# A change to a kernel

A Trainium2 kernel in Tile. Each change is traced through the code before it is run; then its result is given, and at the end why.

## The inputs

From the reference program:

~~~python
D_MODEL = 1024
BATCH = 1
SEQ = 512
DEPTH = 2
CHUNK = 64
Q_BLOCK = 128
PLE_DIM = 256
RMS_EPS = 1e-6
SSM_GROUP_CH = 16
SSM_GROUPS = 16
SSM_WIDTH = SSM_GROUPS * SSM_GROUP_CH
SSM_STATE = 64
FOX_HEADS = 4
FOX_HEAD_DIM = 64
MLA_HEADS = 4
MLA_NOPE_DIM = 64
MLA_ROPE_DIM = 32
MLA_V_DIM = 64
MLA_Q_LORA = 192
MLA_KV_LORA = 128
ROPE_BASE = 10000.0
CHK_HEADS = 4
CHK_HEAD_DIM = 64
LEFT_CHUNKS = 8
REL_CLIP = 256
N_BRANCHES = 4
BRANCH_WIDTH = 256
IN_SIZES = (SSM_WIDTH,
            FOX_HEADS * FOX_HEAD_DIM, FOX_HEADS * FOX_HEAD_DIM, FOX_HEADS * FOX_HEAD_DIM, FOX_HEADS,
            MLA_Q_LORA, MLA_KV_LORA, MLA_ROPE_DIM,
            CHK_HEADS * CHK_HEAD_DIM, CHK_HEADS * CHK_HEAD_DIM, CHK_HEADS * CHK_HEAD_DIM)
D_IN = sum(IN_SIZES)
D_FF = 2816
N_EXPERTS = 8
TOP_K = 2
D_FF_EXPERT = 1408
MOE_BLOCK = 256
N_DENSE = (DEPTH + 1) // 2
N_MOE = DEPTH // 2
kernel_name = "hybrid_streaming_encoder_block"
~~~

The reference program's inputs, by name, type and shape:

~~~text
x: float32 [1, 512, 1024]
p: float32 [2, 1, 512, 256]
positions: int32 [1, 512]
w_in: float32 [2, 1024, 2148]
ssm_a_re: float32 [2, 16, 64]
ssm_a_im: float32 [2, 16, 64]
ssm_log_dt: float32 [2, 16]
ssm_b_re: float32 [2, 16, 64, 16]
ssm_b_im: float32 [2, 16, 64, 16]
ssm_c_re: float32 [2, 16, 16, 64]
ssm_c_im: float32 [2, 16, 16, 64]
ssm_d: float32 [2, 16, 16]
ssm_w_glu: float32 [2, 256, 256]
fox_b_f: float32 [2, 4]
mla_g_q: float32 [2, 192]
mla_w_uq: float32 [2, 192, 384]
mla_g_kv: float32 [2, 128]
mla_w_ukv: float32 [2, 128, 512]
chk_rel_bias: float32 [2, 4, 513]
w_branch: float32 [2, 4, 256, 1024]
w_gate: float32 [2, 4, 1024, 1024]
b_gate: float32 [2, 4, 1024]
w_o: float32 [2, 1024, 1024]
g_mix: float32 [2, 1024]
g_ffn: float32 [2, 1024]
ffn_w1: float32 [1, 1024, 2816]
ffn_w3: float32 [1, 1024, 2816]
ffn_w2: float32 [1, 2816, 1024]
moe_w_router: float32 [1, 1024, 8]
moe_b_router: float32 [1, 8]
moe_w1: float32 [1, 8, 1024, 1408]
moe_w3: float32 [1, 8, 1024, 1408]
moe_w2: float32 [1, 8, 1408, 1024]
g_ple: float32 [2, 1024]
ple_w_gate: float32 [2, 1024, 1024]
ple_w_up: float32 [2, 256, 1024]
g_final: float32 [1024]
~~~

## The kernel

This version passes the check below. Parts that the changes do not touch are left out, as marked.

~~~python
import math
from contextlib import ExitStack, nullcontext
from types import SimpleNamespace
import numpy as np
import concourse.bass as bass
import concourse.tile as tile
from concourse import mybir
from concourse._compat import with_exitstack
F = mybir.dt.float32
FR = mybir.dt.float32r
BF = mybir.dt.bfloat16
I32 = mybir.dt.int32
AF = mybir.ActivationFunctionType
OP = mybir.AluOpType
# ... lines 15 to 17 left out
D = 1024
S = 512
NT = 4
NK = 8
LAYERS = 2
FF = 2816
FE = 1408
NE = 8
EPS = 1e-6
NEG = -1.0e30
TWO_PI = 2.0 * math.pi
C1 = 6.28125
C2 = float(np.float32(np.floor((TWO_PI - C1) * 2.0 ** 19) / 2.0 ** 19))
C3 = TWO_PI - C1 - C2
MAGIC = 12582912.0
PI_LO = 3.1415925
FCH = [(0, 512), (512, 512), (1024, 384)]
NX = 6
NR = NE * 192 + NX * 128
@with_exitstack
def trunk(ctx, tc, I, out, dbg=None):
    nc = tc.nc
    act = nc.scalar.activation
    tt = nc.vector.tensor_tensor
    ts = nc.vector.tensor_scalar
    stt = nc.vector.scalar_tensor_tensor
    gts = nc.gpsimd.tensor_scalar
    gtt = nc.gpsimd.tensor_tensor
    mm = nc.tensor.matmul
    def new_pool(name, bufs=1, space=None, side="left"):
        if space is None:
            return tc.tile_pool(name=name, bufs=bufs, side=side, reuse_waits="tile")
        return tc.tile_pool(name=name, bufs=bufs, space=space)
    def pool(name, bufs, space=None):
        return ctx.enter_context(new_pool(name, bufs, space))
    const = pool("const", 1)
    stat = pool("stat", 1)
    wp = pool("wp", 4)
    tmp = pool("tmp", 2)
    small = pool("small", 2)
    pa = pool("pa", 4, PSUM)
    pb = pool("pb", 4, PSUM)
    dr = pool("dr", 1, DRAM)
    def bank_a():
        return pa.tile([128, 512], F, name="a", tag="a")
    def bank_b():
        return pb.tile([128, 512], F, name="b", tag="b")
    X = []
    for t in range(NT):
        X.append(stat.tile([128, D], F, name=f"x{t}"))
    def load_x(t):
        nc.sync.dma_start(out=X[t], in_=I["x"][t * 128:(t + 1) * 128, :])
    load_x(0)
    cst = const.tile([128, 759], F, name="cst")
    def load_tk(l, c, after=None):
        return load(I["w_in_tk"][l, c], [128, 2, 356], after=after)
    def load_rest():
        nc.sync.dma_start(out=cst, in_=I["consts"])
        load_x(1)
        tk = [load_tk(0, c) for c in range(2)]
        load_x(2)
        tk += [load_tk(0, c) for c in range(2, 4)]
        load_x(3)
        return tk
    ident = cst[:, 0:128]
    invf = cst[:, 384:385]
    sgn = cst[:, 385:386]
    cum_q = [cst[:, 386 + i:387 + i] for i in range(3)]
    cum_k = [cst[:, 389 + i:390 + i] for i in range(3)]
    iota8 = cst[:, 392:400]
    tokid = cst[:, 408:412]
    ones8 = cst[:, 428:436]
    mhalf = const.tile([128, 8], F, name="mhalf")
    nc.gpsimd.memset(mhalf, -0.5)
    iota256 = cst[:, 436:692]
    slots = cst[:, 692:695]
    below = cst[:, 695:759].rearrange("p (e f) -> p e f", e=NE)
    def scaled(raw, hi, lo, gain, m, after=None):
        for i in range(raw.shape[1] // m):
            ms = slice(i * m, i * m + m)
            act(hi[:, ms], raw[:, ms], AF.Copy, scale=gain[:, i:i + 1])
            with tc.issue_after(after.ins) if after else nullcontext():
                done = stt(lo[:, ms], raw[:, ms], gain[:, i:i + 1], hi[:, ms].bitcast(F), op0=OP.mult, op1=OP.subtract)
        return done
    def load(src, shape, pool=None, bufs=None, slot=1024, tag="w", gain=None, after=None, hi_after=None):
        n = int(np.prod(shape[1:]))
        p = wp if pool is None else pool
        raw = wp.tile([128, 1024], F, name="wraw", tag="wraw", bufs=2)
        hi = p.tile([128, slot], FR, name="whi", tag=tag + "hi", bufs=bufs)
        lo = p.tile([128, slot], FR, name="wlo", tag=tag + "lo", bufs=bufs)
        r = raw[:, :n]
        if len(src.shape) == 3:
            r = r.rearrange("p (a b) -> p a b", a=src.shape[1])
        nc.sync.dma_start(out=r, in_=src)
        if gain is None:
            with tc.issue_after(hi_after.ins) if hi_after else nullcontext():
                act(hi[:, :n], raw[:, :n], AF.Copy)
            with tc.issue_after(after.ins) if after else nullcontext():
                tt(out=lo[:, :n], in0=raw[:, :n], in1=hi[:, :n].bitcast(F), op=OP.subtract)
        else:
            scaled(raw[:, :n], hi, lo, gain, n // shape[1], after)
        h, l = hi[:, :n], lo[:, :n]
        if len(shape) == 3:
            h = h.rearrange("p (a b) -> p a b", a=shape[1])
            l = l.rearrange("p (a b) -> p a b", a=shape[1])
        if len(shape) == 4:
            h = h.rearrange("p (a b c) -> p a b c", a=shape[1], b=shape[2])
            l = l.rearrange("p (a b c) -> p a b c", a=shape[1], b=shape[2])
        return h, l
    def at(w, *i):
        return w[0][i], w[1][i]
    ALL = slice(None)
    def mm3(o, a, b, start, stop):
        mm(o, a[0], b[0], start=start, stop=False)
        mm(o, a[0], b[1], start=False, stop=False)
        mm(o, a[1], b[0], start=False, stop=stop)
    def split(ps, hi, lo, scale=None):
        if scale is None:
            return act(hi, ps, AF.Copy), tt(out=lo, in0=ps, in1=hi.bitcast(F), op=OP.subtract)
        else:
            act(hi, ps, AF.Copy, scale=scale)
            stt(lo, ps, scale, hi.bitcast(F), op0=OP.mult, op1=OP.subtract)
    last_pow = [None]
    def rstd_of(ss, n, dim, r=None):
        if r is None:
            r = small.tile([128, 8], F, name="rstd", tag="rstd", bufs=4)
        gts(out=r[:, :n], in0=ss, scalar1=1.0 / dim, scalar2=EPS, op0=OP.mult, op1=OP.add)
        last_pow[0] = gtt(out=r[:, :n], in0=r[:, :n], in1=mhalf[:, :n], op=OP.pow)
        return r
    def norm_rows(t, gb, xn, after=None):
        ss = small.tile([128, 1], F, name="ss", tag="ss", bufs=4)
        act(xn, X[t], AF.Square, accum_out=ss)
        r = rstd_of(ss, 1, D)
        with tc.issue_after(after.ins) if after else nullcontext():
            return stt(xn, X[t], r[:, 0:1], gb, op0=OP.mult, op1=OP.mult)
    def gain_rows(src, np_, dma=nc.sync):
        gb = np_.tile([128, D], F, name="gb", tag="gb", bufs=1)
        dma.dma_start(out=gb, in_=src.to_broadcast([128, D]))
        return gb
    def to_T(xn, t, hT, bank=bank_b):
        for h in range(2):
            ps = bank()
            for k in range(4):
                done = nc.tensor.transpose(ps[:, k * 128:(k + 1) * 128],
                                           xn[:, (4 * h + k) * 128:(4 * h + k + 1) * 128], ident)
            p3 = ps.rearrange("p (k q) -> p k q", k=4)
            cuts = split(p3, hT[0][:, 4 * h:4 * h + 4, t * 128:(t + 1) * 128],
                         hT[1][:, 4 * h:4 * h + 4, t * 128:(t + 1) * 128])
        return done, *cuts
    def hT_tiles(p):
        return (p.tile([128, NK, S], FR, name="hT_hi"), p.tile([128, NK, S], FR, name="hT_lo"))
    def open_norm(gsrc, side, rows_out=None, after_gain=None, dma=nc.sync, depth=2):
        n = SimpleNamespace(stack=ExitStack(), np_stack=ExitStack(), marks=[])
        hp = n.stack.enter_context(new_pool("hp", side=side))
        np_ = n.np_stack.enter_context(new_pool("norm", side=side))
        n.hT = hT_tiles(hp)
        gb = gain_rows(gsrc, np_, dma)
        n.first = None if after_gain is None else after_gain()
        xns = {}
        def rows(t):
            xns[t] = np_.tile([128, D], F, name="xn", bufs=depth)
            n.marks.append(norm_rows(t, gb, xns[t]))
            if rows_out is not None:
                nc.sync.dma_start(out=rows_out[t * 128:(t + 1) * 128, :], in_=xns[t])
        def turn(t):
            done = to_T(xns[t], t, n.hT)
            if t == NT - 1:
                n.np_stack.close()
            return done
        n.rows, n.turn = rows, turn
        return n
    def start_norm(n):
        for t in range(NT):
            n.rows(t)
            if t < NT - 1:
                n.turn(t)
    def reduce_angle(p, th, shape):
        n = p.tile(shape, F, name="ra_n", tag="ra_n", bufs=1)
        r = p.tile(shape, F, name="ra_r", tag="ra_r", bufs=1)
        ts(n, th, 1.0 / TWO_PI, MAGIC, op0=OP.mult, op1=OP.add)
        ts(n, n, MAGIC, None, op0=OP.subtract)
        stt(r, n, -C1, th, op0=OP.mult, op1=OP.add)
        stt(r, n, -C2, r, op0=OP.mult, op1=OP.add)
        stt(r, n, -C3, r, op0=OP.mult, op1=OP.add)
        ts(r, r, PI_LO, -PI_LO, op0=OP.min, op1=OP.max)
        return r
    ident_b = const.tile([128, 128], BF, name="ident_b")
    caus_b = const.tile([128, 128], BF, name="caus_b")
    tri_b = const.tile([128, 128], BF, name="tri_b")
    onesm_b = const.tile([128, 128], BF, name="onesm_b")
    half_b = const.tile([1, 128], BF, name="half_b")
    neg_b = const.tile([1, 64], BF, name="neg_b")
    rope = const.tile([128, S], F, name="rope")
    GP = const.tile([128, LAYERS, NK], F, name="GP")
    PB = const.tile([128, LAYERS, 7, 8], F, name="PB")
    def setup():
        with tc.issue_after(last_pow[0].ins):
            nc.gpsimd.tensor_copy(ident_b, ident)
            gts(out=caus_b, in0=cst[:, 128:256], scalar1=NEG, scalar2=None, op0=OP.mult)
            nc.gpsimd.tensor_copy(tri_b, cst[:, 256:384])
        nc.gpsimd.memset(onesm_b, 1.0)
        nc.sync.dma_start(out=GP, in_=I["g_ple"])
        gts(out=GP, in0=GP, scalar1=0.5, scalar2=None, op0=OP.mult)
        nc.gpsimd.memset(half_b, 0.0)
        nc.gpsimd.memset(half_b[:, 0:64], 1.0)
        nc.gpsimd.memset(neg_b, NEG)
        with new_pool("rp", side="right") as rp:
            pi = rp.tile([128, S], I32, name="pi")
            nc.sync.dma_start(out=pi, in_=I["positions"].to_broadcast([128, S]))
            ang = rp.tile([128, S], F, name="ang")
            nc.vector.tensor_copy(ang, pi)
            ts(ang, ang, invf, None, op0=OP.mult)
            r = reduce_angle(rp, ang, [128, S])
            sh = rp.tile([64, S], F, name="sh")
            act(sh, r[0:64], AF.Sin, scale=0.5)
            stt(rope[0:64], sh, -2.0, sh, op0=OP.mult, op1=OP.mult)
            ts(rope[0:64], rope[0:64], 1.0, None, op0=OP.add)
            act(rope[64:128], r[64:128], AF.Sin)
            ts(rope[64:128], rope[64:128], sgn[64:128], None, op0=OP.mult)
    def setup_ssm():
        with new_pool("sp", side="right") as sp:
            q = sp.tile([128, LAYERS, 3, 8], F, name="spar")
            nc.sync.dma_start(out=q, in_=I["ssm_par"].rearrange("l p a b -> p l a b"))
            sh3 = [128, LAYERS, 8]
            ar, ai, ld = q[:, :, 0, :], q[:, :, 1, :], q[:, :, 2, :]
            def T(nm):
                return sp.tile(sh3, F, name=nm)
            dt, mag, th, sn, cs, t1, t2, den, nr = (T("s" + str(i)) for i in range(9))
            act(dt, ld, AF.Exp)
            tt(out=t1, in0=ar, in1=dt, op=OP.mult)
            act(mag, t1, AF.Exp)
            tt(out=th, in0=ai, in1=dt, op=OP.mult)
            r = reduce_angle(sp, th, sh3)
            act(sn, r, AF.Sin)
            act(t1, r, AF.Sin, scale=0.5)
            stt(cs, t1, -2.0, t1, op0=OP.mult, op1=OP.mult)
            ts(cs, cs, 1.0, None, op0=OP.add)
            Ar, Ai, Cr, Ci, E4r, E4i, rho = (PB[:, :, i, :] for i in range(7))
            tt(out=Ar, in0=mag, in1=cs, op=OP.mult)
            tt(out=Ai, in0=mag, in1=sn, op=OP.mult)
            tt(out=den, in0=ar, in1=ar, op=OP.mult)
            tt(out=t1, in0=ai, in1=ai, op=OP.mult)
            tt(out=den, in0=den, in1=t1, op=OP.add)
            nc.vector.reciprocal(den, den)
            ts(nr, Ar, 1.0, None, op0=OP.subtract)
            tt(out=t1, in0=nr, in1=ar, op=OP.mult)
            tt(out=t2, in0=Ai, in1=ai, op=OP.mult)
# ... lines 265 to 282 left out
    def s5_prep(l, after):
        with new_pool("s5p", side="right") as p:
            made = [s5_maps(l, h, p, after) for h in range(2)]
# ... lines 286 to 289 left out
    def s5_maps(l, h, p, after):
# ... lines 291 to 311 left out
        with tc.issue_after(after.ins):
# ... lines 313 to 318 left out
        with tc.issue_after(after.ins):
# ... lines 320 to 343 left out
    def s5_reads(l, h, p, cz, cmul, big):
# ... lines 345 to 351 left out
        gts(out=Qi, in0=Qi, scalar1=-1.0, scalar2=None, op0=OP.mult)
        nc.gpsimd.dma_start(out=s5d[l][:, 2, hs, :], in_=s5_flat(Qr))
        nc.gpsimd.dma_start(out=s5d[l][:, 3, hs, :], in_=s5_flat(Qi))
    def s5_powers(l, h, p):
# ... lines 356 to 367 left out
        while n < 128:
# ... lines 369 to 378 left out
            if n < 64:
# ... lines 380 to 385 left out
                gts(out=ni_, in0=b1, scalar1=2.0, scalar2=None, op0=OP.mult)
# ... lines 387 to 390 left out
    def s5(l, u_src, yT, tt_pool):
        with new_pool("s5") as p:
# ... lines 393 to 409 left out
            for c, PT in enumerate((PT0, PT1)):
                for h in range(2):
# ... lines 412 to 415 left out
                    wps.append(ps.rearrange("p (a b) -> p a b", a=4))
# ... lines 417 to 463 left out
    def in_tile(l, idx, hT, consume, **kw):
        ps = bank_a()
        w = load(I["w_in_T"][l, idx], [128, NK, 128], **kw)
# ... lines 467 to 469 left out
    def cols(gain, k):
        return None if gain is None else gain[:, k:]
    def rows_k(chunks, nper, width, hT, nk, consume, bank=bank_a, gain=None, ws=(), **kw):
        pss = [bank() for _ in range(NT)]
        for k in range(nk):
            if k % nper == 0:
                w = ws[k // nper] if k // nper < len(ws) else load(chunks(k // nper), [128, min(nper, nk - k), width], gain=cols(gain, k), **kw)
# ... lines 477 to 485 left out
    def rows_t(chunks, nper, width, hT, nk, consume, before=None, nx=None, ws=None, last=None, gain=None, **kw):
        ws = ws or [load(chunks(c), [128, min(nper, nk - c * nper), width], gain=cols(gain, c * nper), **kw)
                    for c in range((nk + nper - 1) // nper)]
        for t in range(NT):
            if before is not None:
                before(t)
            q = slice(t * 128, (t + 1) * 128)
            if last is not None and t == NT - 1:
                last(q, ws)
                return
            ps = bank_a()
            for k in range(nk):
                mm3(ps[:, :width], at(hT, ALL, k, q), at(ws[k // nper], ALL, k % nper, ALL),
                    start=(k == 0), stop=(k == nk - 1))
            consume(t, ps)
            if nx is not None and (last is None or t < NT - 2):
                follow(nx, t)
    def residual(h):
        def f(t, ps):
            xs = X[t][:, h * 512:(h + 1) * 512]
            tt(out=xs, in0=xs, in1=ps, op=OP.add)
        return f
    def attention(ap, kind, qk, V, vh, yps, a, T):
        for b in range(4):
            n = 128 * (b + 1)
            s = bank_b()
            qs = slice(b * 128, (b + 1) * 128)
            for i, (qT, kT) in enumerate(qk):
                mm(s[:, :n], qT[:, qs], kT[:, :n], start=(i == 0), stop=(kind == "chk" and i == len(qk) - 1))
            if kind == "fox":
                mm(s[:, n - 128:n], ident_b, caus_b, start=False, stop=True)
            if kind == "mla":
                mm(s[:, n - 64:n], half_b, neg_b, start=False, stop=True)
            mx = small.tile([128, 2], F, name="mx", tag="mx", bufs=6)
            src = s
            P = ap.tile([128, S], F, name="P", tag="P", bufs=3)
            if kind == "chk":
                tt(out=P[:, :n], in0=s[:, :n], in1=T[:, S - n:S], op=OP.add)
                src = P
            nc.vector.tensor_reduce(out=mx[:, 0:1], in_=src[:, :n], axis=AX.X, op=OP.max, negate=True)
            act(P[:, :n], src[:, :n], AF.Exp, bias=mx[:, 0:1], accum_out=mx[:, 1:2])
            nc.vector.reciprocal(mx[:, 1:2], mx[:, 1:2])
            ts(P[:, :n], P[:, :n], mx[:, 1:2], None, op0=OP.mult)
            pt = bank_b()
            for kb in range(b + 1):
                nc.tensor.transpose(pt[:, kb * 128:(kb + 1) * 128], P[:, kb * 128:(kb + 1) * 128], ident)
            PT = ap.tile([128, S], F, name="PT", tag="PT", bufs=3)
            if b % 2:
                act(PT[:, :n], pt[:, :n], AF.Copy)
            else:
                nc.vector.tensor_copy(PT[:, :n], pt[:, :n])
            for kb in range(b + 1):
                mm(yps[64 * a:64 * a + 64, qs], V[:, kb, vh * 64:(vh + 1) * 64], PT[:, kb * 128:(kb + 1) * 128],
                   start=(kb == 0), stop=(kb == b))
    def mixer(l, N, nxt):
        with ExitStack() as mx_stack:
            mx_stack.enter_context(N.stack)
            hT = N.hT
            prep_stack = mx_stack.enter_context(ExitStack())
            p0 = prep_stack.enter_context(new_pool("tk", side="right"))
            TK = p0.tile([128, NT, 356], F, name="TK")
            rows_t(None, 2, 356, hT, NK,
                   lambda t, ps: act(TK[:, t, :], ps[:, :356], AF.Copy),
                   before=lambda t: N.turn(t) if t == NT - 1 else None,
                   ws=N.first or [load_tk(l, c, N.marks[c // 2]) for c in range(4)])
            if l == 0:
                setup()
            ay_stack = mx_stack.enter_context(ExitStack())
            ab = ay_stack.enter_context(new_pool("ab"))
            yp = ay_stack.enter_context(new_pool("yp"))
            A = [ab.tile([128, S], F, name=f"A{m}") for m in range(NK)]
            bg = ab.tile([128, 4, NK], F, name="bg")
            nc.sync.dma_start(out=bg, in_=I["b_gate"][l])
            ts(bg, bg, 0.5, None, op0=OP.mult)
            def y_tiles():
                return (yp.tile([128, 2, S], FR, name="y_hi", bufs=2), yp.tile([128, 2, S], FR, name="y_lo", bufs=2))
            def gates(bi, dst, after=None):
                g = []
                for m in range(NK):
                    ps = bank_a()
                    w = load(I["w_gate"][l, bi, m], [128, NK, 128], after=after if m < 3 else None)
                    for k in range(NK):
                        mm3(ps, at(w, ALL, k, ALL), at(hT, ALL, k, ALL), start=(k == 0), stop=(k == NK - 1))
                    t_ = dst(m)
                    act(t_, ps, AF.Tanh, scale=0.5, bias=bg[:, bi, m:m + 1])
                    g.append(t_)
                return g
            def product(bi, yT, g, first):
                for m in range(NK):
                    if m % 4 == 0:
                        wb = load(I["w_branch"][l, bi, m // 4], [128, 2, 512])
                    ps2 = bank_a()
                    ms = slice((m % 4) * 128, (m % 4) * 128 + 128)
                    for k in range(2):
                        mm3(ps2, at(wb, ALL, k, ms), at(yT, ALL, k, ALL), start=(k == 0), stop=(k == 1))
                    if first:
                        stt(A[m], A[m], 1.0, ps2, op0=OP.add, op1=OP.mult)
                    else:
                        stt(g[m], g[m], 1.0, ps2, op0=OP.add, op1=OP.mult)
                        gtt(out=A[m], in0=A[m], in1=g[m], op=OP.add)
            at_stack = mx_stack.enter_context(ExitStack())
            ap0 = at_stack.enter_context(new_pool("at0"))
            cqa = [ap0.tile([128, S], FR, name=f"cqa{i}") for i in range(2)]
            cqb = ap0.tile([128, S], FR, name="cqb")
            ckv = [ap0.tile([128, S], FR, name=f"ckv{i}") for i in range(2)]
            krot = ap0.tile([64, S], F, name="krot")
            z = ap0.tile([128, NT, 4], F, name="z")
            cumq = ap0.tile([128, S], FR, name="cumq")
            cumk = ap0.tile([128, S], FR, name="cumk")
            ap = at_stack.enter_context(new_pool("at"))
            def prep(p2):
                gqk = p2.tile([128, 320], F, name="gqk")
                nc.sync.dma_start(out=gqk, in_=I["mla_g"][l:l + 1, :].to_broadcast([128, 320]))
                ss = small.tile([128, 8], F, name="ss8", tag="ss8")
                jk = p2.tile([128, 192], F, name="jk")
                for t in range(NT):
                    act(jk, TK[:, t, 4:196], AF.Square, accum_out=ss[:, t:t + 1])
                    act(jk[:, :128], TK[:, t, 196:324], AF.Square, accum_out=ss[:, 4 + t:5 + t])
                rq = rstd_of(ss[:, 0:4], 4, 192)
                rk = rstd_of(ss[:, 4:8], 4, 128)
# ... lines 606 to 663 left out
            def values(idx):
                V = ap.tile([128, NT, 256], F, name="V", tag="V", bufs=2)
                rows_k(lambda c: I["w_in_v"][l, idx, c], 4, 256, hT, NK,
                       lambda t, ps: evacs.append(act(V[:, t, :], ps[:, :256], AF.Copy)))
                return V
            marks, evacs = [], []
            def unit_chk(cp, pr, V, yT):
# ... lines 671 to 678 left out
                in_tile(l, 6 + pr, hT, cq, hi_after=evacs[3] if pr else None)
                k2 = [qk_tile(cp, f"dk{a}", 9) for a in range(2)]
                kl = qk_tile(cp, "dl", 9)
                def ck(ps):
# ... lines 683 to 686 left out
                    for a in range(2):
                        own = halves(a)[0]
                        marks.append(tt(out=kl[own], in0=ps[own], in1=k2[a][own].bitcast(F), op=OP.subtract))
                in_tile(l, 8 + pr, hT, ck, hi_after=evacs[3] if pr else None)
# ... lines 691 to 699 left out
            def unit_fox(fp, pr, V, yT):
                tiles = []
                def con(sc, cum, order):
                    p1 = [qk_tile(fp, f"f{order}c{a}", 11) for a in range(2)]
                    p2 = [qk_tile(fp, f"f{order}s{a}", 11) for a in range(2)]
                    tiles.append((p1, p2))
# ... lines 706 to 725 left out
            def unit_mla(mp, pr, V, yT, wuq, wuk):
# ... lines 727 to 729 left out
                for i in range(2):
                    ps = bank_a()
                    ws = slice((2 * i + pr) * 128, (2 * i + pr) * 128 + 128)
                    mm3(ps, at(wuq, ALL, 0, ws), cqa, start=True, stop=False)
                    mm(ps, wuq[0][:, 1, ws], cqb, start=False, stop=False)
                    mm(ps, wuq[1][0:64, 1, ws], cqb[0:64], start=False, stop=True)
# ... lines 736 to 759 left out
            with new_pool("atc") as cp:
                for pr in range(2):
                    unit_chk(cp, pr, V, yD)
                    if pr == 0:
                        if l == 0:
                            setup_ssm()
                        s5_prep(l, marks[1])
            with new_pool("prf") as p2:
                prep_fox(p2)
            gates(3, lambda m: A[m], marks[1])
# ... lines 770 to 783 left out
            with new_pool("atm") as mp:
                wuq = load(I["mla_w_uq"][l], [128, 2, 512], pool=mp, bufs=1, tag="uq")
                wuk = load(I["mla_w_ukv"][l], [128, 512], pool=mp, bufs=1, slot=512, tag="uk")
# ... lines 787 to 812 left out
    def ffn(l, N, nxt):
        hT = N.hT
# ... lines 815 to 817 left out
        for half in range(2):
            G = []
            for f in range(11):
                fi = half * 11 + f
                pss = [bank_a(), bank_a()]
                wt = [load(I[w_][fi], [128, NK, 128], after=N.marks[fi] if fi < 2 else None) for w_ in ("ffn_w1", "ffn_w3")]
# ... lines 824 to 827 left out
                if fi == 0:
                    up(slice(0, 384))
                    N.turn(NT - 1)
# ... lines 831 to 839 left out
                G.append(g)
# ... lines 841 to 847 left out
            for h in range(2):
                if half == 0 or h == 0:
                    pss = [bank_b() for _ in range(NT)]
                    for f in range(11):
                        if f % 2 == 0:
                            w = load(src(h, f), [128, min(2, 11 - f), 512])
# ... lines 854 to 857 left out
                else:
                    ws = [load(src(h, f), [128, min(2, 11 - f), 512], pool=fp, bufs=6) for f in range(0, 11, 2)]
                    ts_.close()
                    N.stack.close()
                    nx = nxt()
                    for t in range(NT):
                        ps = bank_a()
                        for f in range(11):
                            dn(ps, f, t, ws[f // 2])
# ... lines 867 to 870 left out
    def ple(l, N, nxt):
        with N.stack, ExitStack() as fs:
            hT = N.hT
# ... lines 874 to 876 left out
            ws = getattr(N, "ws", ())
            if not ws:
                pT = load(I["pT"][l], [128, 2, S])
                wu = [load(I["ple_w_up"][l, h], [128, 2, 512]) for h in range(2)]
            if final:
                pp = fs.enter_context(new_pool("ple"))
                N.turn(NT - 1)
            else:
                N.turn(NT - 1)
# ... lines 886 to 888 left out
            for h in () if ws else range(2):
# ... lines 890 to 895 left out
            def con(h):
                def f(t, ps):
                    if ws and t == 0:
                        nc.sync.dma_start(out=U[:, :, h * 512:h * 512 + 512], in_=ud[h].rearrange("(t p) f -> p t f", p=128))
                    t_ = t_first if (h, t) == (0, 0) else pp.tile([128, S], F, name="t", tag="t", bufs=3)
                    act(t_, ps, AF.Tanh, scale=N.rstd[:, t:t + 1])
                    stt(t_, t_, 1.0, U[:, t, h * 512:(h + 1) * 512], op0=OP.add, op1=OP.mult)
                    xs = X[t][:, h * 512:(h + 1) * 512]
                    tt(out=xs, in0=xs, in1=t_, op=OP.add)
                return f
            rows_k(lambda c: I["ple_w_gate"][l, 0, c], 2, 512, hT, NK, con(0), bank=bank_b, gain=GP[:, l, :], ws=ws, after=N.done[2])
            if not final:
                nx = nxt()
            if not final:
                rows_t(lambda c: I["ple_w_gate"][l, 1, c], 2, 512, hT, NK, con(1), nx=nx, gain=GP[:, l, :], pool=pp, bufs=4)
                return nx
            t = NT - 1
            x, gb = X[t], nx.gb
            xn = nx.pool.tile([128, D], F, name="xl")
            sq = nx.pool.tile([128, 512], F, name="sq")
            ss = nx.pool.tile([128, 8], F, name="part")
            inv = 1.0 / math.sqrt(D)
            act(sq, x[:, 0:512], AF.Square, scale=inv, accum_out=ss[:, 0:1])
            gtt(out=xn[:, 0:512], in0=x[:, 0:512], in1=gb[:, 0:512], op=OP.mult)
            def last(q, ws):
                for i in range(2):
# ... lines 922 to 924 left out
                    for k in range(NK):
                        mm3(ps[:, 0:256], at(hT, ALL, k, q), at(ws[k // 2], ALL, k % 2, cs),
                            start=(k == 0), stop=(k == NK - 1))
                    t_ = pp.tile([128, S], F, name="t", tag="t", bufs=3)[:, 0:256]
                    act(t_, ps[:, 0:256], AF.Tanh, scale=N.rstd[:, t:t + 1])
                    stt(t_, t_, 1.0, U[:, t, 512 + 256 * i:768 + 256 * i], op0=OP.add, op1=OP.mult)
                    done = tt(out=xs, in0=xs, in1=t_, op=OP.add)
                    act(sq[:, cs], xs, AF.Square, scale=inv, accum_out=ss[:, 1 + i:2 + i])
                    if i == 0:
                        gts(out=ss[:, 3:4], in0=ss[:, 0:1], scalar1=ss[:, 1:2], scalar2=EPS, op0=OP.add, op1=OP.add)
                        nx.rows(NT - 2, done)
                gtt(out=ss[:, 4:5], in0=ss[:, 2:3], in1=ss[:, 3:4], op=OP.add)
                gtt(out=ss[:, 4:5], in0=ss[:, 4:5], in1=mhalf[:, 0:1], op=OP.pow)
                r = ss[:, 4:5]
                act(xn[:, 0:512], xn[:, 0:512], AF.Copy, scale=r)
                nc.scalar.dma_start(out=out[q, 0:512], in_=xn[:, 0:512])
                stt(xn[:, 512:D], x[:, 512:D], r, gb[:, 512:D], op0=OP.mult, op1=OP.mult)
                nc.sync.dma_start(out=out[q, 512:D], in_=xn[:, 512:D])
            rows_t(lambda c: I["ple_w_gate"][l, 1, c], 2, 512, hT, NK, con(1), nx=nx, last=last, gain=GP[:, l, :], pool=pp, bufs=4)
# ... lines 944 to 955 left out
    def open_moe(l):
        with ExitStack() as es:
            ep = es.enter_context(new_pool("early", side="right"))
            raws = [ep.tile([128, 1024], F, name=f"raw{i}") for i in range(NEARLY)]
            n = open_norm(I["g_ffn"][l:l + 1, :], "right", rows_out=hd)
# ... lines 961 to 969 left out
    def moe(j, l, N, nxt):
# ... lines 971 to 973 left out
        stack.enter_context(N.early)
# ... lines 975 to 992 left out
        pT = load(I["pT"][l], [128, 2, S])
        wu = [load(I["ple_w_up"][l, h], [128, 2, 512]) for h in range(2)]
        w = load(I["moe_w_router"], [128, NK, NE])
        up = SimpleNamespace(n=0)
        def up_rows(after, ps):
            h, t = divmod(up.n, NT)
            up.n += 1
            with tc.issue_after(after.ins):
# ... lines 1001 to 1005 left out
        for q in (slice(0, 384), slice(384, 512)):
            if q.start:
                done = N.turn(NT - 1)[0]
                u0 = up_rows(done, bank_a())
            for k in range(NK):
                mm3(ps[0:8, q], at(w, ALL, k, ALL), at(N.hT, ALL, k, q), start=(k == 0), stop=(k == NK - 1))
        N.stack.close()
# ... lines 1013 to 1024 left out
        for t in range(NT):
            done = nc.tensor.transpose(ps[:, t * 8:(t + 1) * 8], lgT[:, t * 128:(t + 1) * 128], ident[0:8, 0:8])
        for t in range(2):
            up_rows(done, bank_a())()
# ... lines 1029 to 1038 left out
        nc.vector.tensor_reduce(out=rank, in_=over, axis=AX.X, op=OP.add)
# ... lines 1040 to 1047 left out
        for t in range(NT):
            done = mm(ps[:, 32:40], onesm_b, sel[:, t, :], start=(t == 0), stop=(t == NT - 1))
        up_rows(done, bank_b())()
# ... lines 1051 to 1058 left out
        TI = rt.tile([128, 2, NE], I32, name="TI")
# ... lines 1060 to 1062 left out
        def token_ids(es, b, ps, whole=True):
            c = slice(b * 128, (b + 1) * 128)
            for e in es:
# ... lines 1066 to 1068 left out
                for t in range(NT):
                    done = mm(ps[:, (b * NE + e) * 2:(b * NE + e) * 2 + 2], oh_e[:, t, :], tk2[:, t, :],
                              start=(t == 0), stop=(t == NT - 1))
            tm.append(done)
            if whole:
                return numbers(es, b, ps)
        def numbers(es, b, ps):
            q = slice(es[0], es[-1] + 1)
            nc.vector.tensor_reduce(out=tif[:, b, q], in_=ps[:, 16 * b:16 * b + 16].rearrange("p (e c) -> p e c", c=2)[:, q],
                                    axis=AX.X, op=OP.add)
# ... lines 1079 to 1097 left out
        raws = list(N.raws)
# ... lines 1099 to 1123 left out
        def fetch(n, er=None):
            kind, i, k = SEQ[n % NP]
            e = n // NP
            if kind == "u":
                a = (I["moe_w13a"], i) if i < 2 else (I["moe_w13b"], 0)
                src = a[0][e, a[1], k] if er is None else a[0][bass.ds(er, 1), a[1], k].rearrange("o p f -> p (o f)")
            else:
                f = FCH[i][0] + k * 128
                src = I["moe_w2"][e, f:f + 128, :] if er is None else \
# ... lines 1133 to 1139 left out
        def cut(n, pins=None):
            w = width(n)
            raw, (hi, lo) = raws[n % NRAW], at_ring(n)
            if n >= NW:
                gain = GP[:, l, 2 * (n - NW):2 * (n - NW) + 2]
                return scaled(raw, hi, lo, gain, 512)
            with tc.issue_after(pins[0].ins) if pins else nullcontext():
                act(hi[:, :w], raw[:, :w], AF.Copy)
            with tc.issue_after(pins[1].ins) if pins else nullcontext():
                return tt(out=lo[:, :w], in0=raw[:, :w], in1=hi[:, :w].bitcast(F), op=OP.subtract)
        def rows_T(xg, he, banks):
            n = xg.shape[0]
            per = 512 // n
            for h in range(NK // per):
                for k in range(per):
                    done = nc.tensor.transpose(banks[h][:, k * n:(k + 1) * n],
# ... lines 1156 to 1161 left out
            return done
# ... lines 1163 to 1168 left out
        def piece(n, b, he, m=128):
# ... lines 1170 to 1173 left out
            if kind == "u":
                width_, nx = 2 * fw, 4 if quads(m, i) else 2
                first, last = k == 0, k == NK - 1
                st, bank, kk, c = he, pub, k, 0
            else:
                width_, nx = 1024, 4 if m == 32 else 2
                first, last = i == 0 and k == 0, i == 2 and k == fw // 128 - 1
# ... lines 1181 to 1185 left out
            if b == 0:
                dst = pd if kind == "d" else (pa_[2 * (i % 2)], pa_[2 * (i % 2) + 1])
                for q, (sa, w) in enumerate(((0, hi), (0, lo), (1, hi))):
                    for x in range(2):
                        mm(dst[x][:, :w_], st[sa][:, k, :], w[:, cs[x]], start=first and q == 0, stop=last and q == 2)
            else:
                for x in range(nx):
                    r = x * (128 // nx)
                    mm(bank[r:r + m, :w_], st[:, kk, c:c + m], raw[:, cs[x]], start=first, stop=last)
# ... lines 1195 to 1231 left out
        def combine(m, lo):
# ... lines 1233 to 1235 left out
            with tc.issue_after(lo.ins):
                stt(X[t], yg, G.gate[i][:, t:t + 1], X[t], op0=OP.mult, op1=OP.add)
        def merge(both):
            parts = []
            for b in range(2 if both else 1):
# ... lines 1241 to 1245 left out
                parts.append((hi, lo))
            for t in range(NT):
                q = slice(t * 128, (t + 1) * 128)
                for h in range(2):
# ... lines 1250 to 1255 left out
                    xs = X[t][:, h * 512:(h + 1) * 512]
                    stt(xs, o, G.glast[:, t:t + 1], xs, op0=OP.mult, op1=OP.add)
        def expert(e, both, he=None, hb=None, total=NW + len(tail), base=None, er=None):
            base = e * NP if base is None else base
            last = er is None and e == NE - 1
            hold = HOLD if er is None and e == NE - 2 else 0
# ... lines 1262 to 1265 left out
            def done():
# ... lines 1267 to 1276 left out
            def hook(j):
                if e > 0 or er is not None:
# ... lines 1279 to 1286 left out
            def A(j):
# ... lines 1288 to 1294 left out
                done()
            def B(j):
# ... lines 1297 to 1302 left out
                done()
# ... lines 1304 to 1334 left out
            for j in range(4):
                A(28 + j)
                B(28 + j)
                if j == 0 and er is None:
# ... lines 1339 to 1361 left out
        first = gather(xa, TI[:, 0, 0:1])
# ... lines 1363 to 1366 left out
        with tc.issue_after(second.ins):
            put_up(0)
        with tc.issue_after(first.ins):
# ... lines 1370 to 1378 left out
        done = rows_T(xa, heA[0], (pa_[2], pa_[3]))
        up_rows(done, pd[0])()
        put_up(1)
        G = SimpleNamespace()
        def late():
            oh, mv = [], []
            for i in range(2):
# ... lines 1386 to 1388 left out
                nc.vector.tensor_reduce(out=m_, in_=lm, axis=AX.X, op=OP.add)
                oh.append(o_)
                mv.append(m_)
# ... lines 1392 to 1421 left out
            for i in range(2):
                pk = T3(f"pk{i}")
                tt(out=pk, in0=w3, in1=oh[i], op=OP.mult)
                nc.vector.tensor_reduce(out=row[:, i, :], in_=pk, axis=AX.X, op=OP.add)
# ... lines 1426 to 1453 left out
        def extras():
# ... lines 1455 to 1458 left out
            nc.vector.tensor_reduce(out=ief, in_=ie, axis=AX.X, op=OP.add)
# ... lines 1460 to 1494 left out
        for e in range(NE):
# ... lines 1496 to 1500 left out
            if e < NE - 1:
# ... lines 1502 to 1509 left out
                with tc.issue_after(done_.ins):
                    next(rest, None)
            else:
                with tc.If(cv[e] > 128) as c:
                    expert(e, 64, *he)
                with c.Else():
                    expert(e, 0, *he)
        stack.close()
        nx = nxt()
        r2 = [at_ring(NW + i) for i in range(2)]
        v2 = [tuple(x.rearrange("p (a b) -> p a b", a=2) for x in w) for w in r2]
        nx.ws = v2
        start_norm(nx)
        return nx
    def dump(i):
        if dbg is not None:
            for t in range(NT):
                nc.sync.dma_start(out=dbg[i, t * 128:(t + 1) * 128, :], in_=X[t])
    def open_final():
        n = SimpleNamespace(stack=ExitStack())
        fp = n.stack.enter_context(new_pool("fin"))
        gb = gain_rows(I["g_final"], fp)
        def rows(t, after=None):
            xn = fp.tile([128, D], F, name="xn", tag="xn", bufs=2)
            norm_rows(t, gb, xn, after)
            nc.sync.dma_start(out=out[t * 128:(t + 1) * 128, :], in_=xn)
        n.gb, n.pool = gb, fp
        n.rows, n.turn = rows, lambda t: None
        return n
    def open_ple(l):
        n = SimpleNamespace(stack=ExitStack())
        hp = n.stack.enter_context(new_pool("hp", side="right"))
        n.hT = hT_tiles(hp)
        n.rstd = hp.tile([128, NT], F, name="rs")
        junk = hp.tile([128, D], F, name="sq")
        def turn(t):
            n.done = to_T(X[t], t, n.hT, bank_a if l % 2 else bank_b)
            if t == NT - 1:
                for u in range(NT):
                    ss = small.tile([128, 1], F, name="ss", tag="ss", bufs=4)
                    with tc.issue_after(n.done[1].ins):
                        act(junk, X[u], AF.Square, accum_out=ss)
                    rstd_of(ss, 1, D, n.rstd[:, u:u + 1])
        n.rows, n.turn = lambda t: None, turn
        return n
    opens, runs = [], []
    for l in range(LAYERS):
        opens.append(lambda l=l: open_norm(I["g_mix"][l:l + 1, :], "left", after_gain=load_rest if l == 0 else None))
        runs.append(lambda N, nxt, l=l: mixer(l, N, nxt))
        opens.append(lambda l=l: open_moe(l) if l % 2 else open_norm(I["g_ffn"][l:l + 1, :], "right"))
        runs.append(lambda N, nxt, l=l: moe(l // 2, l, N, nxt) if l % 2 else ffn(l, N, nxt))
        opens.append(lambda l=l: open_ple(l))
        runs.append(lambda N, nxt, l=l: ple(l, N, nxt))
    last = min(len(runs), I.get("_stop", 99))
    opens[last:] = [open_final]
    N = opens[0]()
    start_norm(N)
    for i in range(last):
        N = runs[i](N, opens[i + 1])
        dump(i)
    N.stack.close()
def layout(inp):
    f = {k: np.asarray(v) for k, v in inp.items()}
    L = LAYERS
    o = {}
    C = np.ascontiguousarray
    o["x"] = C(f["x"].reshape(S, D))
    o["pT"] = C(f["p"].reshape(L, S, 2, 128).transpose(0, 3, 2, 1)).reshape(L, 128, 1024)
    o["positions"] = C(f["positions"].reshape(1, S))
    w = f["w_in"]
    cols = [w[..., 0:256], w[..., 256:512], w[..., 512:768], w[..., 1380:1636], w[..., 1636:1892]]
    wt = np.concatenate(cols, axis=-1)
    o["w_in_T"] = C(wt.reshape(L, 8, 128, 10, 128).transpose(0, 3, 2, 1, 4)).reshape(L, 10, 128, 1024)
    tk = w[..., 1024:1380]
    o["w_in_tk"] = C(tk.reshape(L, 4, 2, 128, 356).transpose(0, 1, 3, 2, 4)).reshape(L, 4, 128, 712)
    vv = np.stack([w[..., 768:1024], w[..., 1892:2148]], axis=1)
    o["w_in_v"] = C(vv.reshape(L, 2, 2, 4, 128, 256).transpose(0, 1, 2, 4, 3, 5)).reshape(L, 2, 2, 128, 1024)
    def st(a):
        return a.reshape(L, 8, 2, 64)
    are = st(f["ssm_a_re"]).transpose(0, 2, 3, 1).reshape(L, 128, 8)
    aim = st(f["ssm_a_im"]).transpose(0, 2, 3, 1).reshape(L, 128, 8)
    ldt = st(np.repeat(f["ssm_log_dt"][:, :, None], 64, axis=2)).transpose(0, 2, 3, 1).reshape(L, 128, 8)
    o["ssm_par"] = C(np.stack([are, aim, ldt], axis=2))
    bz = np.zeros((L, 2, 64, 2, 8, 2, 16), np.float32)
    cz = np.zeros((L, 2, 64, 2, 8, 2, 16), np.float32)
    for c, (b, cc) in enumerate(((f["ssm_b_re"], f["ssm_c_re"]), (f["ssm_b_im"], f["ssm_c_im"]))):
        b = b.reshape(L, 8, 2, 64, 16)
        cc = cc.reshape(L, 8, 2, 16, 64)
        for g in range(2):
            bz[:, g, :, c, :, g, :] = b[:, :, g].transpose(0, 2, 1, 3)
            cz[:, g, :, c, :, g, :] = cc[:, :, g].transpose(0, 3, 1, 2)
    o["ssm_b"] = C(bz.reshape(L, 128, 2, 8, 32))
    o["ssm_c"] = C(cz.reshape(L, 128, 2, 8, 32))
# ... lines 1603 to 1612 left out
    for pr in range(2):
        a = pe[:, :, 2 * pr:2 * pr + 2].reshape(L, 192, 64)
        b = sw[:, :, 2 * pr:2 * pr + 2].reshape(L, 192, 64)
        parts.append(np.concatenate([a, b], axis=-1))
# ... lines 1617 to 1635 left out
    for nm in ("ffn_w1", "ffn_w3"):
        o[nm] = C(f[nm][0].reshape(8, 128, 22, 128).transpose(2, 1, 0, 3)).reshape(22, 128, 1024)
    o["ffn_w2"] = C(f["ffn_w2"][0].reshape(2, 11, 128, 2, 512).transpose(0, 3, 2, 1, 4))
    o["moe_w_router"] = C(f["moe_w_router"][0].reshape(8, 128, 8).transpose(1, 0, 2))
    o["moe_b_router"] = f["moe_b_router"]
    w13 = np.stack([f["moe_w1"][0], f["moe_w3"][0]], axis=2)
    wa = w13[..., :1024].reshape(NE, 8, 128, 2, 2, 512)
    o["moe_w13a"] = C(wa.transpose(0, 4, 1, 2, 3, 5)).reshape(NE, 2, 8, 128, 1024)
    wb = w13[..., 1024:].reshape(NE, 8, 128, 2, 1, 384)
    o["moe_w13b"] = C(wb.transpose(0, 4, 1, 2, 3, 5)).reshape(NE, 1, 8, 128, 768)
    o["moe_w2"] = f["moe_w2"][0]
    for nm in ("g_mix", "g_ffn"):
        o[nm] = f[nm]
    o["g_ple"] = C(f["g_ple"].reshape(L, 8, 128).transpose(2, 0, 1))
    o["g_final"] = C(f["g_final"].reshape(1, D))
    c = np.zeros((128, 759), np.float32)
    i = np.arange(128)
    c[:, 0:128] = np.eye(128)
    c[:, 128:256] = (i[None, :] > i[:, None])
    c[:, 256:384] = (i[:, None] < i[None, :])
    c[:, 384] = INV_FREQ[(i % 32) % 16]
    c[:, 385] = np.where((i % 32) < 16, -1.0, 1.0)
    for r, col, v in ((0, 386, 1), (1, 387, 1), (2, 388, 1), (3, 388, 1), (2, 389, -1), (3, 390, -1), (0, 391, 1), (1, 391, 1)):
        c[r::32, col] = v
    c[:, 392:400] = np.arange(8)
    c[:, 408:412] = i[:, None] + 128 * np.arange(4)
    c[:, 428:436] = 1.0
    c[:, 436:692] = np.concatenate([np.arange(192), np.arange(128, 192)]) - 4096
    c[:, 692] = i
    c[:, 695:759] = (np.arange(8)[None, :] < np.arange(8)[:, None]).reshape(-1)
    c[:, 693] = np.where(i < 64, 128 + i, 4096)
    c[:, 694] = np.where(i < 64, 4096, 64 + i)
    o["consts"] = c
    return o
INV_FREQ = np.power(10000.0, -np.arange(0, 32, 2) / 32.0).astype(np.float32)
def kernel(**inputs):
    import concourse.bacc as _bacc
    from concourse.bass_utils import run_bass_kernel_spmd as _run
    nc = _bacc.Bacc("TRN2", target_bir_lowering=False, num_devices=1)
    arrays, aps = {}, {}
    for name, a in layout(inputs).items():
        a = np.ascontiguousarray(a)
        arrays[f"in_{name}"] = a
        aps[name] = nc.dram_tensor(f"in_{name}", a.shape, mybir.dt.from_np(a.dtype), kind="ExternalInput").ap()
    out = nc.dram_tensor("out_0", (S, D), F, kind="ExternalOutput").ap()
    with tile.TileContext(nc) as tc:
        trunk(tc, aps, out)
    r = _run(nc, [arrays], core_ids=[0])
    return np.asarray(r.results[0]["out_0"]).reshape(1, S, D)
~~~

## The check

Each version is built for the chip and then run in the instruction-level simulator with its race detector on. The run must end, and the outputs must be finite and agree with the reference within bounds. A version can fail by a data race, a semaphore race, a deadlock, NaN or inf, wrong values, a read of memory that it has not written, or a refusal by the build. The simulator fills memory that was never written with NaN and refuses most reads of bytes that still belong to an earlier tile. Tile gives a tile its slot at its first write; tiles of one tag take their slots in the order in which the code first writes them, while other ready work may be reordered; a deadlock over slots is found when the kernel is built. The race detector takes semaphore waits and drains, with what follows from them, as order. Queue order serves between TensorE's matmuls and transposes, except in the row-tile case below; on another engine it does not order a compute instruction's write after an earlier compute instruction's read, whatever the distance. It also counts as data races, when nothing orders them, two engines on one PSUM bank and 32-partition quadrant, reads included; two matmuls from different row tiles of one tiling mode into one bank and quadrant; and two Pool instructions in which different Q7 cores both read or both write the same 16 partitions, the cores being counted from each operand's start partition. A wait on an engine's compute instruction covers its earlier compute instructions. Most reads of SBUF or PSUM bytes last written under another tensor's name are refused, padding included.

## Change 1, to the kernel above

~~~diff
--- before.py
+++ after.py
@@ -69,12 +69,13 @@
         nc.sync.dma_start(out=X[t], in_=I["x"][t * 128:(t + 1) * 128, :])
     load_x(0)
     cst = const.tile([128, 759], F, name="cst")
-    def load_tk(l, c, after=None):
-        return load(I["w_in_tk"][l, c], [128, 2, 356], after=after)
-    def load_rest():
+    def load_tk(l, c, **kw):
+        return load(I["w_in_tk"][l, c], [128, 2, 356], **kw)
+    def load_first():
         nc.sync.dma_start(out=cst, in_=I["consts"])
         load_x(1)
-        tk = [load_tk(0, c) for c in range(2)]
+    def load_rest(done):
+        tk = [load_tk(0, c, hi_after=done[1], after=done[2] if c else None) for c in range(2)]
         load_x(2)
         tk += [load_tk(0, c) for c in range(2, 4)]
         load_x(3)
@@ -144,9 +145,10 @@
         gts(out=r[:, :n], in0=ss, scalar1=1.0 / dim, scalar2=EPS, op0=OP.mult, op1=OP.add)
         last_pow[0] = gtt(out=r[:, :n], in0=r[:, :n], in1=mhalf[:, :n], op=OP.pow)
         return r
-    def norm_rows(t, gb, xn, after=None):
+    def norm_rows(t, gb, xn, after=None, sq_after=None):
         ss = small.tile([128, 1], F, name="ss", tag="ss", bufs=4)
-        act(xn, X[t], AF.Square, accum_out=ss)
+        with tc.issue_after(sq_after.ins) if sq_after else nullcontext():
+            act(xn, X[t], AF.Square, accum_out=ss)
         r = rstd_of(ss, 1, D)
         with tc.issue_after(after.ins) if after else nullcontext():
             return stt(xn, X[t], r[:, 0:1], gb, op0=OP.mult, op1=OP.mult)
@@ -172,15 +174,20 @@
         np_ = n.np_stack.enter_context(new_pool("norm", side=side))
         n.hT = hT_tiles(hp)
         gb = gain_rows(gsrc, np_, dma)
-        n.first = None if after_gain is None else after_gain()
+        n.first = None
+        if after_gain is not None:
+            after_gain()
         xns = {}
         def rows(t):
             xns[t] = np_.tile([128, D], F, name="xn", bufs=depth)
-            n.marks.append(norm_rows(t, gb, xns[t]))
+            n.marks.append(norm_rows(t, gb, xns[t], sq_after=None))
             if rows_out is not None:
                 nc.sync.dma_start(out=rows_out[t * 128:(t + 1) * 128, :], in_=xns[t])
         def turn(t):
             done = to_T(xns[t], t, n.hT)
+            if t == 0 and after_gain is not None:
+                n.first = load_rest(done)
+                n.turned = done[1]
             if t == NT - 1:
                 n.np_stack.close()
             return done
@@ -215,9 +222,9 @@
             nc.gpsimd.tensor_copy(ident_b, ident)
             gts(out=caus_b, in0=cst[:, 128:256], scalar1=NEG, scalar2=None, op0=OP.mult)
             nc.gpsimd.tensor_copy(tri_b, cst[:, 256:384])
+            gts(out=GP, in0=GP, scalar1=0.5, scalar2=None, op0=OP.mult)
         nc.gpsimd.memset(onesm_b, 1.0)
         nc.sync.dma_start(out=GP, in_=I["g_ple"])
-        gts(out=GP, in0=GP, scalar1=0.5, scalar2=None, op0=OP.mult)
         nc.gpsimd.memset(half_b, 0.0)
         nc.gpsimd.memset(half_b[:, 0:64], 1.0)
         nc.gpsimd.memset(neg_b, NEG)
@@ -547,7 +554,7 @@
             rows_t(None, 2, 356, hT, NK,
                    lambda t, ps: act(TK[:, t, :], ps[:, :356], AF.Copy),
                    before=lambda t: N.turn(t) if t == NT - 1 else None,
-                   ws=N.first or [load_tk(l, c, N.marks[c // 2]) for c in range(4)])
+                   ws=N.first or [load_tk(l, c, after=N.marks[c // 2]) for c in range(4)])
             if l == 0:
                 setup()
             ay_stack = mx_stack.enter_context(ExitStack())
@@ -1554,7 +1561,7 @@
         return n
     opens, runs = [], []
     for l in range(LAYERS):
-        opens.append(lambda l=l: open_norm(I["g_mix"][l:l + 1, :], "left", after_gain=load_rest if l == 0 else None))
+        opens.append(lambda l=l: open_norm(I["g_mix"][l:l + 1, :], "left", after_gain=load_first if l == 0 else None))
         runs.append(lambda N, nxt, l=l: mixer(l, N, nxt))
         opens.append(lambda l=l: open_moe(l) if l % 2 else open_norm(I["g_ffn"][l:l + 1, :], "right"))
         runs.append(lambda N, nxt, l=l: moe(l // 2, l, N, nxt) if l % 2 else ffn(l, N, nxt))
~~~

### Trace

1. The diff, hunk by hunk.
- `load_tk` takes `**kw`. `load_rest` is split: `load_first` loads `cst` and `X[1]`; `load_rest(done)` loads the four tk chunks (tags `wraw`, `whi`, `wlo`) and `X[2]`, `X[3]`.
- `norm_rows` gains `sq_after`, an order edge for the Square on ScalarE.
- `open_norm` calls `after_gain()` without keeping its value, passes `sq_after=None`, and `turn(0)` sets `n.first = load_rest(done)` and `n.turned`.
- In `setup`, `gts(out=GP, in0=GP, scalar1=0.5, ...)` moves up into the `issue_after(last_pow[0].ins)` block. It touches `GP`, [128, 2, 8] fp32 in pool `const`.
- The mixer passes `after=` by keyword, and `opens` passes `load_first`.

2. `load_tk`. The calls are `load_tk(0, c, hi_after=done[1], after=done[2] if c else None)`, `load_tk(0, c)` and `load_tk(l, c, after=N.marks[c // 2])`. `load` has parameters named `after` and `hi_after`, so the names bind. The shape [128, 2, 356] gives 712 columns, inside the 1024 of `wraw`, `whi` and `wlo`. Closed.

3. What is `done` in `load_rest(done)`? `to_T` returns `done, *cuts`, and `split` without a scale returns `act(...)` and `tt(...)`. So `done[0]` is a transpose, `done[1]` the ScalarE copy and `done[2]` the VectorE subtract, all of h = 1. `hi_after` wraps `act(hi[:, :n], ...)` on ScalarE and `after` wraps `tt(out=lo...)` on VectorE. Each edge joins instructions of one engine, the later one traced later. Closed.

4. Can the moved loads deadlock? In `start_norm` the trips are rows(0), turn(0), rows(1), turn(1), rows(2), turn(2), rows(3); the mixer does turn(3).
- Before turn(0) the code writes: `load_x(0)`, the `gb` DMA, `cst`, `load_x(1)`. turn(0) needs `X[0]`, `gb`, `ident` (in `cst`) and `mhalf`, all traced earlier.
- turn(0) then issues tk0, tk1, x2, tk2, tk3, x3. `wraw` has 2 slots: tk2 waits for the cuts of tk0, tk3 for those of tk1.
- The cuts of tk0 and tk1 wait for turn(0)'s cuts, which need only x0, `gb` and `cst`. Nothing there waits for x2 or x3.
- `whi` and `wlo` hold 4 slots each and exactly four chunks take them, so no release is needed. rows(2) reads `X[2]` after x2; rows(3) reads `X[3]` after x3.
No cycle is visible here.

5. Does every reader of `n.first` find it set? `ws=N.first or [...]` is evaluated in the mixer after `start_norm`. For l = 0 turn(0) has run, so it is a list of four pairs; the later reads `ws[k // nper]` run over k = 0..7 with nper = 2, indices 0..3. For l = 1 `after_gain` is None, `n.first` stays None and the list is built with `N.marks[0]` and `N.marks[1]`. `load_rest` is a name in `trunk`, defined before the closure runs. `n.turned` has no printed reader. Closed.

6. `norm_rows` with `sq_after=None` enters `nullcontext()`, and the Square is the same instruction as before. The other caller, `open_final`, leaves the default. Closed.

7. `GP` in `setup`. The lines after the change, in traced order, are:
`gts(out=GP, in0=GP, scalar1=0.5, scalar2=None, op0=OP.mult)`
then `nc.gpsimd.memset(onesm_b, 1.0)`
then `nc.sync.dma_start(out=GP, in_=I["g_ple"])`.
Before the change the DMA stood in front of the multiply. Who writes `GP` before the multiply now?

8. Search for an earlier writer. `GP = const.tile([128, LAYERS, NK], F, name="GP")` is declared just above `setup`; tile() writes nothing. Lines between it and `setup` are printed: only the `PB` declaration. `setup()` is called once, in the mixer at l = 0. Before it run `open_norm`, `start_norm` and the `rows_t` on `TK`, whose loads pass no `gain`. The printed readers `gain=GP[:, l, :]` are in `ple`, and the one in `cut` is in `moe`, both after the first mixer. So no instruction writes `GP` first.

9. Can reordering put the DMA in front? Tile derives dependencies from traced order: the multiply reads and writes `GP`, and the DMA traced later overwrites it, so the DMA is held behind the multiply (write after read and write after write). The edge to `last_pow[0].ins` is a Pool order only; it joins the multiply to a `pow`, not to the DMA. The multiply therefore always executes on 128 × 16 fp32 words that this tile has never had written: either fill NaN, or a tile with no writer when it is read. This is the same on every schedule.

10. What follows if execution went on? The DMA would then leave the raw `g_ple` in `GP`, without the factor 0.5. In `ple` the gate is `act(t_, ps, AF.Tanh, scale=N.rstd[...])` followed by `(t_ + 1.0) * U`, which is the sigmoid form and needs the half. The tanh argument would be doubled, so the outputs would also be wrong. The NaN from the multiply itself would be overwritten by the DMA and would not reach an output. Wrong values would come only after the read.

11. Is the multiply legal apart from that? It is a Pool op on SBUF with an immediate, as before, with `in0` and `out` the same range. The move adds no space and no PSUM access.

12. Weighing. The load order, the edges and the slots of hunks 1 to 4 show no fault. The moved multiply reads `GP` before its only loader, certainly and early, in the first mixer. The later doubled gate argument is a second consequence. The forecast is a refused read of never-written memory; a report as a NaN on the way, or as wrong values if the read is let through, is less likely.

Verdict before the run: it reads memory that it has not written, or goes out of bounds (chance of passing: 2 in 100).

### Result

The version read memory that it had not written, or went out of bounds.

~~~text
RuntimeError: Attempt to read data for sbuf tensor GP_93 (id: 19) accessed memory that's uninitialized
~~~

## Trying a fix

Steps 7 to 9 found it: the message's GP_93 is the tile `GP`, id 19 its tensor number, and the uninitialized read is the moved `gts`. The repair issues the `g_ple` load ahead of the block, so the multiply keeps its new order edge.

~~~diff
--- before.py
+++ after.py
@@ -219,4 +219,5 @@
     PB = const.tile([128, LAYERS, 7, 8], F, name="PB")
     def setup():
+        nc.sync.dma_start(out=GP, in_=I["g_ple"])
         with tc.issue_after(last_pow[0].ins):
             nc.gpsimd.tensor_copy(ident_b, ident)
@@ -225,5 +226,4 @@
             gts(out=GP, in0=GP, scalar1=0.5, scalar2=None, op0=OP.mult)
         nc.gpsimd.memset(onesm_b, 1.0)
-        nc.sync.dma_start(out=GP, in_=I["g_ple"])
         nc.gpsimd.memset(half_b, 0.0)
         nc.gpsimd.memset(half_b[:, 0:64], 1.0)
~~~

The load now writes all of `GP` before the multiply is traced, so the multiply waits for it and leaves the halved gain that `ple` needs. The load depends on nothing earlier in the mixer, and no tile or space is added. The remaining risk is a fault in the reordered tk loads that the refused read hid; steps 2 to 6 show none, so a pass is likely. Chance of passing: 88 in 100.

The patched version passed the check.

The pass bears out that the refused read was the only fault the check meets; the patched version was not run on a chip. The patch cures it: `GP` is loaded before the multiply reads it. It gives up no part of the change, since the multiply stays inside the `issue_after` block. A second such block below the load would also do. The tk loads were not tested alone.

## Why change 1 failed

The deciding rule is the check's ban on reading unwritten memory, applied to Tile's rule that dependencies come from traced order. In the original kernel the `g_ple` load was traced directly before the multiply, and that order made the multiply wait for it. The `issue_after` edge only ties the multiply to a `pow` and supplies no data.

A chip would be harmed too, by the code: the DMA would leave raw `g_ple` in `GP`, so the `scaled` weights in `ple` lose the factor 0.5 and the tanh argument doubles (not run).

The trace in hindsight. Steps 7 to 9 decided it and hold: the swap of two lines, the search for an earlier writer of `GP`, and the traced-order dependency. Recounted: 712 columns against 1024, four chunks in four `whi` and `wlo` slots, two `wraw` slots, 16 words per partition of `GP`. The first result settles that the refusal came at the read. A run that reached a read had passed the build, where a deadlock over slots is found, so step 4's finding on slots agrees with it. The patched version keeps the tk loads and their edges and passes, so the check met no second fault behind the read. Step 10's doubled gate argument is not tested: the failing run stopped first, and in the patched version the multiply follows the DMA. Step 12 miscounts where it finds no fault in hunks 1 to 4: the diff has six hunks and the moved multiply is the fourth, so the hunks without a fault are 1, 2, 3, 5 and 6.

To carry over. When an instruction that reads a tile is moved, check that the write that fills what it reads is still traced before it; an issue edge to another instruction does not replace that write.
